# Rebalancing the first feed-forward block: five plain gate/up pairs instead of six, with the Activation engine's opening schedule tidied and a constant renamed

A Trainium2 kernel in raw Bass, reviewed for correctness before it was run.

## The reference

~~~python
import jax, jax.numpy as jnp
from jax import lax
import numpy as np
D_MODEL = 1024
BATCH = 1
SEQ = 512
DEPTH = 1
MEM_LEN = 256
FOX_HEADS = 8
FOX_HEAD_DIM = 64
DSA_HEADS = 8
DSA_HEAD_DIM = 64
IDX_HEADS = 8
IDX_DIM = 64
MEM_HEADS = 4
MEM_HEAD_DIM = 128
BRANCH_WIDTH = 512
N_BRANCHES = 3
D_FF = 2816
ROPE_THETA = 10000.0
Q_BLOCK = 128
TOPK_MAX = 256
EPS = 1e-6
SPLIT_SIZES = (
    BRANCH_WIDTH, BRANCH_WIDTH, BRANCH_WIDTH,
    FOX_HEADS,
    BRANCH_WIDTH, DSA_HEAD_DIM, DSA_HEAD_DIM,
    IDX_HEADS * IDX_DIM, IDX_DIM, IDX_HEADS,
    BRANCH_WIDTH,
    N_BRANCHES * D_MODEL,
)
SPLIT_POINTS = tuple(int(v) for v in np.cumsum(SPLIT_SIZES)[:-1])
D_IN = int(sum(SPLIT_SIZES))
def rmsnorm(x, g):
    xf = x.astype(jnp.float32)
    y = xf * lax.rsqrt(jnp.mean(xf * xf, axis=-1, keepdims=True) + EPS)
    return (y * g.astype(jnp.float32)).astype(x.dtype)
def swiglu(x, w_gate, w_up, w_down):
    return (jax.nn.silu(x @ w_gate) * (x @ w_up)) @ w_down
def rope_tables(positions, dim, dtype):
    inv_freq = ROPE_THETA ** (-jnp.arange(0, dim, 2, dtype=jnp.float32) / dim)
    ang = positions.astype(jnp.float32)[..., None] * inv_freq
    return jnp.cos(ang)[:, :, None, :].astype(dtype), jnp.sin(ang)[:, :, None, :].astype(dtype)
def rope(x, cos, sin):
    x1, x2 = jnp.split(x, 2, axis=-1)
    return jnp.concatenate([x1 * cos - x2 * sin, x2 * cos + x1 * sin], axis=-1)
def to_blocks(a):
    B, S = a.shape[:2]
    return a.reshape((B, S // Q_BLOCK, Q_BLOCK) + a.shape[2:]).swapaxes(0, 1)
def from_blocks(a):
    nb, B, Q = a.shape[:3]
    return a.swapaxes(0, 1).reshape((B, nb * Q) + a.shape[3:])
def fox_attention(q, k, v, logf):
    B, S, H, hd = q.shape
    c = jnp.cumsum(logf, axis=1)
    c_keys = c.transpose(0, 2, 1)
    key_pos = jnp.arange(S)
    scale = hd ** -0.5
    def block(args):
        qi, ci, bi = args
        qpos = bi * Q_BLOCK + jnp.arange(Q_BLOCK)
        s = jnp.einsum('bqhd,bkhd->bhqk', qi, k).astype(jnp.float32) * scale
        s = s + ci.transpose(0, 2, 1)[..., None] - c_keys[:, :, None, :]
        s = jnp.where(key_pos[None, :] <= qpos[:, None], s, -jnp.inf)
        p = jax.nn.softmax(s, axis=-1)
        return jnp.einsum('bhqk,bkhd->bqhd', p.astype(v.dtype), v)
    out = lax.map(block, (to_blocks(q), to_blocks(c), jnp.arange(S // Q_BLOCK)))
    return from_blocks(out).reshape(B, S, H * hd)
def dsa_attention(q, k, v, iq, ik, iw, k_sel):
    B, S, H, hd = q.shape
    key_pos = jnp.arange(S)
    scale = hd ** -0.5
    gather = jax.vmap(lambda a, i: a[i])
    def block(args):
        qi, iqi, iwi, bi = args
        qpos = bi * Q_BLOCK + jnp.arange(Q_BLOCK)
        sc = jnp.einsum('bqhd,bkd->bqhk', iqi, ik).astype(jnp.float32)
        score = jnp.einsum('bqh,bqhk->bqk', iwi.astype(jnp.float32), jax.nn.relu(sc))
        score = jnp.where((key_pos[None, :] <= qpos[:, None])[None], score, -jnp.inf)
        _, idx = lax.top_k(score, k_sel)
        valid = idx <= qpos[None, :, None]
        ks = gather(k, idx)
        vs = gather(v, idx)
        s = jnp.einsum('bqhd,bqkd->bqhk', qi, ks).astype(jnp.float32) * scale
        s = jnp.where(valid[:, :, None, :], s, -jnp.inf)
        p = jax.nn.softmax(s, axis=-1)
        return jnp.einsum('bqhk,bqkd->bqhd', p.astype(vs.dtype), vs)
    out = lax.map(block, (to_blocks(q), to_blocks(iq), to_blocks(iw), jnp.arange(S // Q_BLOCK)))
    return from_blocks(out).reshape(B, S, H * hd)
def memory_attention(q, km, vm):
    B, S, H, hd = q.shape
    s = jnp.einsum('bshd,bmhd->bhsm', q, km).astype(jnp.float32) * hd ** -0.5
    p = jax.nn.softmax(s, axis=-1)
    return jnp.einsum('bhsm,bmhd->bshd', p.astype(vm.dtype), vm).reshape(B, S, H * hd)
def first_inputs(seed: int = 0) -> dict:
    key = jax.random.key(seed)
    ks = jax.random.split(key, 24)
    f32 = jnp.float32
    def w(k, shape, fan_in):
        return jax.random.normal(k, shape, f32) * fan_in ** -0.5
    def gain(k, shape):
        return 1.0 + 0.02 * jax.random.normal(k, shape, f32)
    L = DEPTH
    return {
        "x": jax.random.normal(ks[0], (BATCH, SEQ, D_MODEL), f32),
        "mem": jax.random.normal(ks[1], (BATCH, MEM_LEN, D_MODEL), f32),
        "positions": jnp.broadcast_to(jnp.arange(SEQ, dtype=jnp.int32), (BATCH, SEQ)),
        "ffn1_norm": gain(ks[2], (L, D_MODEL)),
        "ffn1_w_gate": w(ks[3], (L, D_MODEL, D_FF), D_MODEL),
        "ffn1_w_up": w(ks[4], (L, D_MODEL, D_FF), D_MODEL),
        "ffn1_w_down": w(ks[5], (L, D_FF, D_MODEL), D_FF),
        "mix_norm": gain(ks[6], (L, D_MODEL)),
        "mem_norm": gain(ks[7], (L, D_MODEL)),
        "w_in": w(ks[8], (L, D_MODEL, D_IN), D_MODEL),
        "b_forget": 3.0 + 0.5 * jax.random.normal(ks[9], (L, FOX_HEADS), f32),
        "fox_q_norm": gain(ks[10], (L, FOX_HEAD_DIM)),
        "fox_k_norm": gain(ks[11], (L, FOX_HEAD_DIM)),
        "dsa_q_norm": gain(ks[12], (L, DSA_HEAD_DIM)),
        "dsa_k_norm": gain(ks[13], (L, DSA_HEAD_DIM)),
        "mem_q_norm": gain(ks[14], (L, MEM_HEAD_DIM)),
        "mem_k_norm": gain(ks[15], (L, MEM_HEAD_DIM)),
        "w_mem_kv": w(ks[16], (L, D_MODEL, 2 * BRANCH_WIDTH), D_MODEL),
        "w_branch": w(ks[17], (L, N_BRANCHES, BRANCH_WIDTH, D_MODEL), BRANCH_WIDTH),
        "w_out": w(ks[18], (L, D_MODEL, D_MODEL), D_MODEL),
        "ffn2_norm": gain(ks[19], (L, D_MODEL)),
        "ffn2_w_gate": w(ks[20], (L, D_MODEL, D_FF), D_MODEL),
        "ffn2_w_up": w(ks[21], (L, D_MODEL, D_FF), D_MODEL),
        "ffn2_w_down": w(ks[22], (L, D_FF, D_MODEL), D_FF),
    }
def first_block(x, mem, positions, ffn1_norm, ffn1_w_gate, ffn1_w_up, ffn1_w_down, mix_norm,
              mem_norm, w_in, b_forget, fox_q_norm, fox_k_norm, dsa_q_norm, dsa_k_norm,
              mem_q_norm, mem_k_norm, w_mem_kv, w_branch, w_out, ffn2_norm, ffn2_w_gate,
              ffn2_w_up, ffn2_w_down):
    B, S, D = x.shape
    M = mem.shape[1]
    k_sel = min(TOPK_MAX, S // 4)
    cos, sin = rope_tables(positions, DSA_HEAD_DIM, x.dtype)
    cos_i, sin_i = rope_tables(positions, IDX_DIM, x.dtype)
    h = x
    for l in range(DEPTH):
        h = h + 0.5 * swiglu(rmsnorm(h, ffn1_norm[l]), ffn1_w_gate[l], ffn1_w_up[l], ffn1_w_down[l])
        u = rmsnorm(h, mix_norm[l])
        (fq, fk, fv, ff, dq, dk, dv, iq, ik, iw, mq, g) = jnp.split(u @ w_in[l], SPLIT_POINTS, axis=-1)
        fq = rmsnorm(fq.reshape(B, S, FOX_HEADS, FOX_HEAD_DIM), fox_q_norm[l])
        fk = rmsnorm(fk.reshape(B, S, FOX_HEADS, FOX_HEAD_DIM), fox_k_norm[l])
        fv = fv.reshape(B, S, FOX_HEADS, FOX_HEAD_DIM)
        logf = jax.nn.log_sigmoid(ff.astype(jnp.float32) + b_forget[l].astype(jnp.float32))
        o_a = fox_attention(fq, fk, fv, logf)
        dq = rope(rmsnorm(dq.reshape(B, S, DSA_HEADS, DSA_HEAD_DIM), dsa_q_norm[l]), cos, sin)
        dk = rope(rmsnorm(dk[:, :, None, :], dsa_k_norm[l]), cos, sin)[:, :, 0, :]
        iq = rope(iq.reshape(B, S, IDX_HEADS, IDX_DIM), cos_i, sin_i)
        ik = rope(ik[:, :, None, :], cos_i, sin_i)[:, :, 0, :]
        iw = iw * (IDX_HEADS ** -0.5 * IDX_DIM ** -0.5)
        o_b = dsa_attention(dq, dk, dv, iq, ik, iw, k_sel)
        km, vm = jnp.split(rmsnorm(mem, mem_norm[l]) @ w_mem_kv[l], 2, axis=-1)
        km = rmsnorm(km.reshape(B, M, MEM_HEADS, MEM_HEAD_DIM), mem_k_norm[l])
        vm = vm.reshape(B, M, MEM_HEADS, MEM_HEAD_DIM)
        mq = rmsnorm(mq.reshape(B, S, MEM_HEADS, MEM_HEAD_DIM), mem_q_norm[l])
        o_c = memory_attention(mq, km, vm)
        branches = jnp.stack([o_a, o_b, o_c], axis=2)
        proj = jnp.einsum('bsnw,nwd->bsnd', branches, w_branch[l])
        gates = jax.nn.sigmoid(g.reshape(B, S, N_BRANCHES, D))
        h = h + jnp.sum(gates * proj, axis=2) @ w_out[l]
        h = h + 0.5 * swiglu(rmsnorm(h, ffn2_norm[l]), ffn2_w_gate[l], ffn2_w_up[l], ffn2_w_down[l])
    return h
D_MIX = D_MODEL
C_CONV = D_MIX // 2
C_POOL = D_MIX - C_CONV
CONV_HEADS = 8
CONV_WIDTH = 31
POOL_WINDOWS = (2, 4, 8, 16)
N_POOL_GROUPS = len(POOL_WINDOWS)
POOL_GROUP = C_POOL // N_POOL_GROUPS
D_IN_2 = 2 * C_CONV + C_POOL
D_FF_2 = ((8 * D_MODEL // 3 + 255) // 256) * 256
RMS_EPS = 1e-6
LN_EPS = 1e-5
def rmsnorm_2(x, g):
    xf = x.astype(jnp.float32)
    y = xf * lax.rsqrt(jnp.mean(xf * xf, axis=-1, keepdims=True) + RMS_EPS)
    return (y * g.astype(jnp.float32)).astype(x.dtype)
def layernorm(x, g, b):
    xf = x.astype(jnp.float32)
    mu = jnp.mean(xf, axis=-1, keepdims=True)
    var = jnp.mean(jnp.square(xf - mu), axis=-1, keepdims=True)
    y = (xf - mu) * lax.rsqrt(var + LN_EPS)
    return (y * g.astype(jnp.float32) + b.astype(jnp.float32)).astype(x.dtype)
def conformer_conv_group(a, gate, w_dw, b_dw, ln_g, ln_b):
    u = a * jax.nn.sigmoid(gate)
    k = w_dw.astype(u.dtype)[:, None, :]
    v = lax.conv_general_dilated(
        u, k, window_strides=(1,), padding=[(CONV_WIDTH - 1, 0)],
        dimension_numbers=("NWC", "WIO", "NWC"),
        feature_group_count=C_CONV) + b_dw.astype(u.dtype)
    v = layernorm(v, ln_g, ln_b)
    return jax.nn.silu(v)
def multiscale_pool_group(p, w_pool, s_pool):
    seq = p.shape[1]
    pos = jnp.arange(seq)
    outs = []
    for i, w in enumerate(POOL_WINDOWS):
        seg = p[..., i * POOL_GROUP:(i + 1) * POOL_GROUP].astype(jnp.float32)
        cs = jnp.cumsum(seg, axis=1)
        lag = jnp.pad(cs, ((0, 0), (w, 0), (0, 0)))[:, :seq]
        cnt = jnp.minimum(pos + 1, w).astype(jnp.float32)[None, :, None]
        y = ((cs - lag) / cnt - seg).astype(p.dtype)
        outs.append(jnp.einsum("bsg,gh->bsh", y, w_pool[i]))
    return jnp.concatenate(outs, axis=-1) * s_pool
def swiglu_2(x, w_gate, w_up, w_down):
    return (jax.nn.silu(x @ w_gate) * (x @ w_up)) @ w_down
def second_inputs(seed: int = 0) -> dict:
    key = jax.random.key(seed)
    ks = jax.random.split(key, 20)
    f = jnp.float32
    n = lambda k, s, sc: jax.random.normal(k, s, f) * sc
    return {
        "x": jax.random.normal(ks[0], (BATCH, SEQ, D_MODEL), f),
        "g_mix": 1.0 + n(ks[1], (DEPTH, D_MODEL), 0.05),
        "w_in": n(ks[2], (DEPTH, D_MODEL, D_IN_2), D_MODEL ** -0.5),
        "b_in": n(ks[3], (DEPTH, D_IN_2), 0.02),
        "w_dw": n(ks[4], (DEPTH, CONV_WIDTH, C_CONV), CONV_WIDTH ** -0.5),
        "b_dw": n(ks[5], (DEPTH, C_CONV), 0.02),
        "ln_g": 1.0 + n(ks[6], (DEPTH, C_CONV), 0.05),
        "ln_b": n(ks[7], (DEPTH, C_CONV), 0.02),
        "w_pool": n(ks[8], (DEPTH, N_POOL_GROUPS, POOL_GROUP, POOL_GROUP), POOL_GROUP ** -0.5),
        "s_pool": 1.0 + n(ks[9], (DEPTH, C_POOL), 0.1),
        "w_out": n(ks[10], (DEPTH, D_MIX, D_MODEL), D_MIX ** -0.5),
        "g_ffn": 1.0 + n(ks[11], (DEPTH, D_MODEL), 0.05),
        "w_gate": n(ks[12], (DEPTH, D_MODEL, D_FF_2), D_MODEL ** -0.5),
        "w_up": n(ks[13], (DEPTH, D_MODEL, D_FF_2), D_MODEL ** -0.5),
        "w_down": n(ks[14], (DEPTH, D_FF_2, D_MODEL), D_FF_2 ** -0.5),
        "g_final": 1.0 + n(ks[15], (D_MODEL,), 0.05),
    }
def second_block(x, g_mix, w_in, b_in, w_dw, b_dw, ln_g, ln_b, w_pool, s_pool,
              w_out, g_ffn, w_gate, w_up, w_down, g_final):
    h = x
    for l in range(DEPTH):
        xn = rmsnorm_2(h, g_mix[l])
        z = xn @ w_in[l] + b_in[l]
        a = z[..., :C_CONV]
        gate = z[..., C_CONV:2 * C_CONV]
        p = z[..., 2 * C_CONV:]
        y_conv = conformer_conv_group(a, gate, w_dw[l], b_dw[l], ln_g[l], ln_b[l])
        y_pool = multiscale_pool_group(p, w_pool[l], s_pool[l])
        y = jnp.concatenate([y_conv, y_pool], axis=-1)
        h = h + y @ w_out[l]
        h = h + swiglu_2(rmsnorm_2(h, g_ffn[l]), w_gate[l], w_up[l], w_down[l])
    return rmsnorm_2(h, g_final)
def setup_inputs(seed=0):
    out = dict(first_inputs(seed))
    for name, value in second_inputs(seed + 1).items():
        if name != "x":
            out[name + "_2"] = value
    return out
def reference(
    x, mem, positions, ffn1_norm, ffn1_w_gate, ffn1_w_up, ffn1_w_down, mix_norm, mem_norm, w_in,
    b_forget, fox_q_norm, fox_k_norm, dsa_q_norm, dsa_k_norm, mem_q_norm, mem_k_norm, w_mem_kv,
    w_branch, w_out, ffn2_norm, ffn2_w_gate, ffn2_w_up, ffn2_w_down, g_mix_2, w_in_2, b_in_2,
    w_dw_2, b_dw_2, ln_g_2, ln_b_2, w_pool_2, s_pool_2, w_out_2, g_ffn_2, w_gate_2, w_up_2,
    w_down_2, g_final_2,
):
    x = first_block(
        x, mem, positions, ffn1_norm, ffn1_w_gate, ffn1_w_up, ffn1_w_down, mix_norm, mem_norm,
        w_in, b_forget, fox_q_norm, fox_k_norm, dsa_q_norm, dsa_k_norm, mem_q_norm, mem_k_norm,
        w_mem_kv, w_branch, w_out, ffn2_norm, ffn2_w_gate, ffn2_w_up, ffn2_w_down,
    )
    return second_block(
        x, g_mix_2, w_in_2, b_in_2, w_dw_2, b_dw_2, ln_g_2, ln_b_2, w_pool_2, s_pool_2, w_out_2,
        g_ffn_2, w_gate_2, w_up_2, w_down_2, g_final_2,
    )
_drawn_inputs = setup_inputs
def setup_inputs(seed=0):
    import zlib
    import numpy as np
    out = dict(_drawn_inputs(seed))
    spreads = {}
    factors = {'ffn1_norm': 4.72,
     'mix_norm': 4.511,
     'mem_norm': 8.0,
     'fox_q_norm': 8.0,
     'fox_k_norm': 8.0,
     'dsa_q_norm': 8.0,
     'dsa_k_norm': 8.0,
     'mem_q_norm': 8.0,
     'mem_k_norm': 8.0,
     'ffn2_norm': 6.614,
     'b_in_2': 38.186,
     'b_dw_2': 20.163,
     'ln_g_2': 84.683,
     'ln_b_2': 200.0,
     'g_mix_2': 8.0,
     's_pool_2': 8.0,
     'g_ffn_2': 8.0}
    for name, (base, spread) in spreads.items():
        noise = np.random.default_rng([zlib.crc32(name.encode()), seed]).standard_normal(out[name].shape)
        drawn = base * np.exp(spread * noise) if base else spread * noise
        out[name] = __import__('jax').numpy.asarray(drawn.astype(out[name].dtype))
    for name, factor in factors.items():
        out[name] = (out[name] * factor).astype(out[name].dtype)
    return out
~~~

## The kernel before

This version passed the check below.

Parts that the change does not touch are left out, as marked.

~~~python
from contextlib import ExitStack
import numpy as np
import concourse.bass as bass
from concourse import mybir
ALU = mybir.AluOpType
ACT = mybir.ActivationFunctionType
F32 = mybir.dt.float32
F32R = mybir.dt.float32r
BF16 = mybir.dt.bfloat16
I32 = mybir.dt.int32
P = 128
D = 1024
S = 512
MEM = 256
DK = D // P
BW = 512
BK = BW // P
HEADS = 8
HD = 64
MHEADS = 4
FF = 2816
FC = FF // P
QB = S // P
TOPK = min(256, S // 4)
TAPS = 31
WINDOWS = (2, 4, 8, 16)
PADW = WINDOWS[-1]
EPS = 1e-6
LN_EPS = 1e-5
MASKED = -1.0e30
TAKEN = -3.0e38
TURN_RAD = float(2 * np.pi)
TURN_1S = (6.28125, 0.0019378662109375, -2.562999725341797e-06, 3.968374517882012e-09)
ROUNDER = 1.5 * 2.0 ** 23
PI_BELOW = 3.1415925
RING = 4
LEAD = 2
FIRST = ((0, slice(0, 2 * P)), (0, slice(2 * P, 4 * P)), (1, slice(0, 4 * P)), (0, slice(4 * P, 8 * P)),
         (1, slice(4 * P, 8 * P)))
FIRST_AT = (0, 2, 3, 4, 6)
DVE_LOWS = 4
WARM = 7
IN_STEPS = (["ik"] + ["fq"] * 4 + ["fk"] * 4 + ["iq", "mq", "iq", "dq"] + ["fv", "km", "vm", "dq"] * 3
            + ["fv", "km", "vm", "dk", "mq", "iq", "mq", "mq", "iq"])
GATES = 3 * DK
PLAINS = {"g1": 6, "g2": 5, "g3": 5}
HALF = S // 2
ND_OF, E_OF, NF_OF, NG_OF, B21, B22, B11, B12 = range(8)
N_GU, N_DN, N_IN, N_BR, N_WO, N_IN2, N_WO2 = 2 * FC, FC, len(IN_STEPS) + GATES, 12, 8, 12, 8
U_GU1 = 0
U_DN1 = U_GU1 + N_GU
U_IN = U_DN1 + N_DN
U_BR = U_IN + N_IN
U_WO = U_BR + N_BR
U_GU2 = U_WO + N_WO
U_DN2 = U_GU2 + N_GU
U_IN2 = U_DN2 + N_DN
U_WO2 = U_IN2 + N_IN2
U_GU3 = U_WO2 + N_WO2
U_DN3 = U_GU3 + N_GU
UNITS = U_DN3 + N_DN
STACK = 4
BLOCK = P // STACK
STACKED = (1, 2, 3)
CONV_BLOCKS = len(STACKED) * STACK
TAP_GROUPS = (TAPS + STACK) // STACK
VEC_COLS = {}
for _name, _n in (("ffn1_norm", 8), ("mix_norm", 8), ("mem_norm", 8), ("ffn2_norm", 8), ("g_mix_2", 8),
                  ("g_ffn_2", 8), ("g_final_2", 8), ("fox_q_norm", 1), ("fox_k_norm", 1), ("dsa_q_norm", 1),
                  ("dsa_k_norm", 1), ("mem_q_norm", 1), ("mem_k_norm", 1), ("b_forget", HEADS), ("b_in_2", 12),
                  ("w_dw_2", 2 * TAPS), ("w_taps_2", CONV_BLOCKS * TAP_GROUPS), ("b_dw_2", 4), ("ln_g_2", 4), ("ln_b_2", 4), ("s_pool_2", 4),
                  ("inv_freq", 1), ("pool_inv", len(WINDOWS) * PADW)):
    VEC_COLS[_name] = (sum(n for _, n in VEC_COLS.values()), _n)
NV = sum(n for _, n in VEC_COLS.values())
IN2_STEPS = ["a", "s"] * 4 + ["p"] * 4
WINDOW_OF = (3, 2, 1, 0)
CONV_AFTER = {6: 1, 8: 2, 9: 3}
FIRST_GROUP = {1: 2, 2: 0, 3: 0}
DVE_TAPS = {0: TAPS, 1: STACK * FIRST_GROUP[1] - 1}
STEP_TAPS = {"a": 5, "s": 5, "p": 0}
ITEMS = ([("idx", h, q, (q + 1) * P) for q in range(1, QB) for h in range(HEADS)]
         + [("fox", 2 * c + i, q, (q + 1) * P) for c in range(HEADS // 2) for q in range(QB) for i in range(2)]
         + [("dsa", 2 * c + i, q, (q + 1) * P) for c in range(HEADS // 2) for q in range(QB) for i in range(2)]
         + [("mem", h, q, MEM) for h in range(MHEADS) for q in range(QB)])
N_IDX = sum(it[0] == "idx" for it in ITEMS)
PAIRS, IDX_PAIRS = len(ITEMS) // 2, N_IDX // 2
TURN_LAG, WEIGH_LAG = 1, 2
ROUNDS = TOPK // 8
FLUSH = 3
FILLS = ([14, 14, 20] + [{"idx": 12, "fox": 10, "dsa": 10, "mem": 8}[ITEMS[2 * p][0]] for p in range(PAIRS)]
         + [0] * WEIGH_LAG)
BETWEEN = 3
GATE_MM = 3 * DK
POOL_HALF = [(k, m) for ks, ms in (((7, 6), (2, 3, 6, 7)), ((5, 4), (2, 3, 6, 7)), ((7, 6, 5, 4), (4, 5)),
                                   ((7, 6, 5, 4), (0, 1))) for k in ks for m in ms]
def gate_steps():
    done, out = 0, []
    for n, k in enumerate(FILLS):
        done += k
        while len(out) < GATES and done >= GATE_MM * (len(out) + 1):
            out.append(n - FLUSH)
    return out + [PAIRS + WEIGH_LAG - 1] * (GATES - len(out))
GATE_STEP = gate_steps()
LAST_READ = [next(n for n in range(len(FILLS)) if sum(FILLS[:n + 1]) >= GATE_MM * (GATES - 1) + 3 * k + 3) - FLUSH
             for k in range(DK)]
def build(nc, T):
    ctx = ExitStack()
    with ctx:
        base = [16512]
        def at(name, shape, dt, offset=None):
            size = int(np.prod(shape[1:])) * 4
            if offset is None:
                offset = base[0]
                base[0] += size + (-size) % 32
            return nc.alloc_sbuf_tensor_at(name, shape, dt, offset=offset)
        raw_at = base[0]
# ... lines 117 to 219 left out
        bank = [ctx.enter_context(nc.psum_tensor(f"bank{i}", [P, S], F32)) for i in range(8)]
        sems = {}
        def sem(name):
            if name not in sems:
                sems[name] = ctx.enter_context(nc.semaphore(name))
# ... lines 225 to 235 left out
        NORM = ("fq", "fk", "dk", "dq", "mq", "km")
        ROPE = ("iq", "ik", "dq", "dk")
        TURN = ("fv", "vm", "ik", "dk")
        INPUTS = ("ffn1", "mix", "ffn2", "mix2", "ffn3", "final")
        NORMS = ("ffn1", "mix", "mem", "ffn2", "mix2", "ln", "ffn3", "final")
# ... lines 241 to 269 left out
        SPLITS = {}
# ... lines 271 to 275 left out
        LAST = max(SPLITS) + 1
        POOL_SQUARES = 5
        POOL_OUT = 2
        STORES = (2, 3, 4, 5, 0, 6, 7, 1)
        FINAL_ADDS = 1
        MEM_STEP = 0
        SEARCH0 = HEADS // 2
        FORGET_STEP = 9
        GAIN = {"ffn1": "ffn1_norm", "ffn2": "ffn2_norm", "ffn3": "g_ffn_2"}
# ... lines 285 to 290 left out
        def before(name, count):
            return ("g1", "g2", "g3").index(name) * count
        def pairs_before(name, count):
            return count * sum(FC - PLAINS[s] for s in ("g1", "g2", "g3")[:before(name, 1)])
        def halves_of(tile):
            return tile.rearrange("p (a n) -> p a n", n=HALF)
# ... lines 297 to 306 left out
        def _(sp):
            def first_x(m):
                sp.dma_start(h[:, m, :], T["x_t"][:, m, :]).then_inc(sem(f"x_loaded{m}"), 16)
            def constant(dst, src):
                sp.dma_start(dst[:, :], T[src]).then_inc(sem("constants_loaded"), 16)
            def first_weights(part):
                u, cols = FIRST[part]
                sp.dma_start(raw[:, u, cols], T["weights"][u, :, cols]
                             ).then_inc(raw_loaded[u] if part >= 3 else sem(f"first_raw{part}"), 16)
            first_weights(0)
            first_x(0)
# ... lines 318 to 358 left out
        def _(pool):
# ... lines 360 to 381 left out
            def gate_up_lows(name, first, u0):
                plain, mixed = PLAINS[name], FC - PLAINS[name]
                def pair_low(q, i=None):
                    def at(n, step):
# ... lines 386 to 416 left out
            pool.wait_ge(sem("squares_totalled"), DK - 1)
            gate_up_lows("g1", DVE_LOWS, U_GU1)
            low_parts(U_DN1, U_IN + 2)
            add_squares("mix")
# ... lines 421 to 441 left out
            add_squares("ffn2")
            gate_up_lows("g2", U_GU2 + 2, U_GU2)
            low_parts(U_DN2, U_IN2 + 2)
            add_squares("mix2")
# ... lines 446 to 457 left out
            add_squares("ffn3")
            gate_up_lows("g3", U_GU3 + 2, U_GU3)
            low_parts(U_DN3, UNITS)
            add_squares("final")
# ... lines 462 to 466 left out
        def _(pe):
# ... lines 468 to 495 left out
            def pair_start(name, u0, out0, out1):
                for k in range(DK + 3):
                    for unit, out, c in ((u0, out0, k), (u0 + 1, out1, k - 3)):
# ... lines 499 to 503 left out
                        else:
                            for part, (of, cols) in enumerate(FIRST):
                                if of == unit and cols.start == c * P:
                                    pe.wait_ge(sem("first_low"), part + 1)
                        if unit == u0:
                            pe.wait_ge(sem("input_low"), fed(name, c))
# ... lines 510 to 530 left out
            def gate_up(name, feed, u0):
                plain, mixed = PLAINS[name], FC - PLAINS[name]
                pair_start(feed, u0, bank[0][:, :], bank[1][:, :])
                if feed == "ffn1":
# ... lines 535 to 574 left out
            def first_product(name, up):
                plain = PLAINS[name]
                pe.wait_ge(sem("xmix_low"), before(name, 4) + 4)
                pe.wait_ge(sem("ff_hidden"), before(name, FC) + plain - 1)
                pe.wait_ge(sem("quarter_low"), pairs_before(name, 1) + 1)
                mixed_product(bank[2 * (plain % 2)][:, 0:HALF], wh[:, up % RING, 0:S], quarter_low, B11).then_inc(sem("products"), 1)
            def mixed_pair(name, p, u, i=None):
                def at(n, step):
                    return n if i is None else i * (2 * step) + n
                plain, mixed = PLAINS[name], FC - PLAINS[name]
                up, gate, b = u % RING, (u + 1) % RING, 2 * ((plain + p) % 2)
                first, second = slice(0, HALF), slice(HALF, S)
# ... lines 587 to 693 left out
            for _ in range(WARM):
                pe.matmul(bank[7][:, 0:MEM], km[:, 0, 0:P], km[:, 0, :], start=True, stop=True)
            gate_up("g1", "ffn1", U_GU1)
            down("g1", U_DN1)
            def gate_products():
                for g in range(GATES):
# ... lines 700 to 702 left out
                    for k in range(DK):
                        for part in range(3):
                            if k == 0 and part == 0:
                                pe.wait_ge(low_done, u + 1)
                                if g >= 2:
                                    pe.wait_ge(sem("gates_out"), g - 1)
                            w = slice(k * P, (k + 1) * P)
                            mm = pe.matmul(bank[g % 2][:, :], (wl if part == 1 else wh)[:, u % RING, w],
                                           (xl if part == 2 else xh)[:, k, :],
                                           start=(k == 0 and part == 0), stop=(k == DK - 1 and part == 2))
                            if k == DK - 1 and part == 2:
                                mm.then_inc(unit_done, 1)
                            elif g == GATES - 1 and part == 2:
                                mm.then_inc(sem("input_read"), 1)
                            yield
# ... lines 718 to 732 left out
            def scores(p):
# ... lines 734 to 740 left out
                size = ext // parts
                for part in range(parts):
                    for n in (2 * p, 2 * p + 1):
                        left, right = score_operands(n)
                        cols = slice(part * size, part * size + size)
                        last = part == parts - 1
                        mm = pe.matmul(score_banks[n % 3][:, cols], left, right[:, cols], start=True,
                                       stop=not (kind == "fox" and last))
# ... lines 749 to 842 left out
            spread_last("wo", U_WO + N_WO - 2, (mgh[:, DK - 2, :], mgl[:, DK - 2, :]), (mgh[:, DK - 1, :], mgl[:, DK - 1, :]))
            gate_up("g2", "ffn2", U_GU2)
            down("g2", U_DN2)
            def conv_taps(c):
                pe.wait_ge(sem(f"stacked_low{c}"), 16 * STACK * STACK // 2)
# ... lines 848 to 922 left out
            spread_last("wo2", U_WO2 + 6, (wo2_high[:, 2, :], wo2_low[:, 2, :]), (wo2_high[:, 3, :], wo2_low[:, 3, :]))
            gate_up("g3", "ffn3", U_GU3)
            down("g3", U_DN3)
            pe.wait_ge(sem("residual_added"), added("final", 4))
            def last_sums(square, first, last):
# ... lines 928 to 950 left out
        def _(act):
# ... lines 952 to 1037 left out
                            act.wait_ge(sem("in_roped"), k - 2)
                        half = HD // 2
                        for to in range(0, HD if kind in ("dk", "ik") else P, half):
                            of = to + (half if to % HD == 0 else -half)
                            mm = act.copy(halves[k % 2][to:to + half, :], t_in[i % 4][of:of + half, :])
                        mm.then_inc(sem("in_rotated"), 1)
                    if j == FORGET_STEP + 8:
                        act.wait_ge(sem("forget_out"), 1)
                        act.dma_start(T["forget_sums"], cum[0:HEADS, :]).then_inc(sem("forget_stored"), 16)
                    for t, step in ((ki, 0), (kd, IN_STEPS.index("dk"))):
                        if j == step + 4:
                            act.wait_ge(sem("in_roped"), upto_step(IN_STEPS, ROPE, step))
                            act.dma_start(t[HD:P, :], t[0:HD, :]).then_inc(sem("shared_keys"), 16)
            def gate_up(name, feed_name, u0):
                plain, mixed = PLAINS[name], FC - PLAINS[name]
                def silu(c):
                    act.wait_ge(sem("ff_gate"), before(name, FC) + c + 1)
                    act.activation(tiles[c % 2][:, :], tiles[c % 2][:, :], ACT.Silu).then_inc(sem("ff_silu"), 1)
                def mixed_input(k):
                    act.wait_ge(sem("xmix_made"), before(name, 4) + k + 1)
                    act.copy(xmix[k][:, :, 0:HALF], xsum[k % 3][:, 0:7, :]).then_inc(sem("xmix_high"), 1)
                def copy_product(dst, src, at):
                    act.wait_ge(sem("products"), pairs_before(name, 5) + at)
                    act.copy(dst, src).then_inc(sem("copied"), 1)
                def sum_high(dst, src, at):
                    act.wait_ge(sem("sums"), pairs_before(name, 4) + at)
                    act.copy(dst, src).then_inc(sem("sum_high"), 1)
                def silu_pair(p, i=None):
                    def at(n, step):
                        return n if i is None else i * (2 * step) + n
                    b = bank[2 * ((plain + p) % 2)]
                    act.wait_ge(unit_done, at(u0 + 2 * (plain + p) + 2, 2))
                    act.wait_ge(sem("ff_gate"), at(before(name, FC) + plain + p + 1, 1))
                    act.activation(b[:, :], b[:, :], ACT.Silu, scale=-1.0).then_inc(sem("ff_silu"), 1)
                def frame(p, i=None):
                    def at(n, step):
                        return n if i is None else i * (2 * step) + n
                    u, c, b = u0 + 2 * (plain + p) + 2, p % 2, 2 * ((plain + p) % 2)
                    more = i is not None or p < mixed - 1
                    gate = (u + 1) % RING
                    high(u, i=i)
                    if p >= 0:
                        copy_product(copies[:, c, 1, :], bank[b][:, 0:HALF], at(5 * p + 2, 5))
                        copy_product(copies[:, c, 2, :], bank[b + 1][:, HALF:S], at(5 * p + 3, 5))
                    if more:
                        act.wait_ge(raw_loaded[gate], at(16 * ((u + 1) // RING + 1), 8))
                        act.wait_ge(unit_done, at(u + 1 - RING + 1, 2))
                        act.copy(wh[:, gate, S:2 * S], raw[:, gate, S:2 * S]).then_inc(high_done, 1)
                        sum_high(sum_h[0][:, :], sums[0][:, :], at(4 * p + 5, 4))
                        sum_high(sum_h[1][:, :], sums[1][:, :], at(4 * p + 6, 4))
                        sum_high(wh[:, gate, 0:S], raw[:, gate, 0:S], at(4 * p + 7, 4))
                        if p >= 0:
                            copy_product(copies[:, 1 - c, 0, :], bank[2 - b][:, 0:HALF], at(5 * p + 5, 5))
                            act.wait_ge(sem("products"), pairs_before(name, 5) + at(5 * p + 6, 5))
                        sum_high(sum_h[2][:, :], sums[2 + (p + 1) % 2][:, :], at(4 * p + 8, 4))
                    else:
                        high(u + 1)
                if u0:
                    high(u0 + 2)
                    high(u0 + 3)
                    feed_root(feed_name, bank[4])
                    high(u0 + 4)
                    silu(0)
                    high(u0 + 5)
                    mixed_input(0)
                    high(u0 + 6)
                    mixed_input(1)
                    silu(1)
                    high(u0 + 7)
                    mixed_input(2)
                    if plain > 4:
                        high(u0 + 8)
                    mixed_input(3)
                    silu(2)
                    if plain > 4:
                        high(u0 + 9)
                        silu(3)
                    if plain > 5:
                        high(u0 + 10)
                        high(u0 + 11)
                        silu(4)
                else:
                    feed_root(feed_name, bank[4])
                    high(6)
                    silu(0)
                    high(7)
                    mixed_input(0)
                    silu(1)
                    mixed_input(1)
                    high(8)
                    mixed_input(2)
                    high(9)
                    silu(2)
                    high(10)
                    mixed_input(3)
                    silu(3)
                    high(11)
                    silu(4)
                frame(-1)
                copy_product(copies[:, 0, 0, :], bank[2 * (plain % 2)][:, 0:HALF], 1)
                silu(plain - 1)
                looped = mixed // 2 * 2 - 2
                with act.Fori(0, looped // 2) as i:
                    for c in range(2):
                        frame(c, i)
                        silu_pair(c, i)
                for p in range(looped, mixed):
                    frame(p)
                    if p == mixed - 1:
                        for f in range(4):
                            hidden_split(name, f)
                    silu_pair(p)
            def hidden_split(name, f):
                plain, mixed = PLAINS[name], FC - PLAINS[name]
                act.wait_ge(sem("ff_hidden"), before(name, FC) + (plain + f + 1 if f < mixed else f - mixed + 1))
                act.copy(hidden_high(f), hidden(f)).then_inc(sem("ff_high"), 1)
            def rotary_tables():
                act.wait_ge(sem("angles"), 1)
                act.activation(turns[:, :], ang[:, :], ACT.Abs).then_inc(sem("act_own"), 1)
                act.activation(sin[:, :], ang[:, :], ACT.Sin).then_inc(sem("sine"), 1)
                act.wait_ge(sem("act_own"), 1)
                act.activation(cos[:, :], turns[:, :], ACT.Sin, bias=eps[:, 2:3], scale=-1.0
                               ).then_inc(sem("sine"), 1)
            def down(name, u0, loads=(), between=None):
                for f in range(FC - 2):
                    after(u0 + f)
                    if f == 0:
                        act.wait_ge(unit_done, u0)
                    for j in ((2 * f + 4, 2 * f + 5) if f < 2 else (f + 6,) if f + 6 < FC else ()):
                        hidden_split(name, j)
                    if f == 1 and between:
                        between()
                for dst, src, name in loads:
                    act.dma_start(dst, T[src]).then_inc(sem(name), 16)
                after(u0 + FC - 2)
            act.dma_start(vec[:, 0:DK], T["vectors"][:, 0:DK]).then_inc(sem("gains_loaded"), 16)
            for m in (1, 3):
                act.dma_start(h[:, m, :], T["x_t"][:, m, :]).then_inc(sem(f"x_loaded{m}"), 16)
            for m in range(DK):
                if m in FIRST_AT:
                    part = FIRST_AT.index(m)
                    u, cols = FIRST[part]
                    act.wait_ge(raw_loaded[u] if part >= 3 else sem(f"first_raw{part}"), 16)
                    act.copy(wh[:, u, cols], raw[:, u, cols]).then_inc(high_done if part >= 3 else sem("first_high"), 1)
                if m == 0:
                    act.wait_ge(sem("gains_loaded"), 16)
                act.wait_ge(sem(f"x_loaded{m}"), 16)
                feed_high("ffn1_norm", m)
            high(2)
            act.wait_ge(sem("eps_set"), 4)
            act.wait_ge(sem("vectors_loaded"), 16)
# ... lines 1189 to 1193 left out
            high(5)
            gate_up("g1", "ffn1", U_GU1)
            down("g1", U_DN1, ((mem_in[:, :, :], "mem_t", "mem_loaded"), (tri[:, :], "triangle", "triangle_loaded")),
                 rotary_tables)
            feed("mix", "mix_norm", U_IN - 1)
# ... lines 1199 to 1280 left out
            feed("ffn2", "ffn2_norm", U_GU2 - 1)
            gate_up("g2", "ffn2", U_GU2)
            down("g2", U_DN2, ((wpool[:, :, :], "pool_weights", "pool_weights_loaded"),))
            feed("mix2", "g_mix_2", U_IN2 - 1)
            def stack(c):
# ... lines 1286 to 1344 left out
            feed("ffn3", "g_ffn_2", U_GU3 - 1)
            gate_up("g3", "ffn3", U_GU3)
            down("g3", U_DN3)
            act.activation(root[:, 0, 0:1], eps[:, 0:1], ACT.Sqrt).then_inc(sem("act_own"), 1)
            act.wait_ge(sem("act_own"), 4)
# ... lines 1350 to 1359 left out
        def _(dve):
# ... lines 1361 to 1414 left out
            def gate_up(name, feed_name, u0):
                plain, mixed = PLAINS[name], FC - PLAINS[name]
                def plain_taken(c):
                    p = c % 2
# ... lines 1419 to 1601 left out
                                                 in1=norm_banks[k % 2][0:m, 0:n], op0=ALU.mult, op1=ALU.mult
                                                 ).then_inc(sem("in_normed"), 1)
                    i = j - 3
                    if i >= 0 and IN_STEPS[i] in ROPE:
                        k, kind, c = upto_step(IN_STEPS, ROPE, i), IN_STEPS[i], chunk_of(IN_STEPS, i)
                        m = HD if kind in ("dk", "ik") else P
                        t = t_in[i % 4][0:m, :]
                        out = {"iq": iq[:, c, :], "dq": dq[:, c, :], "ik": ki[0:HD, :], "dk": kd[0:HD, :]}[kind]
                        dve.wait_ge(sem("in_rotated"), k)
                        dve.tensor_tensor(halves[k % 2][0:m, :], halves[k % 2][0:m, :], sin[0:m, :], ALU.mult)
                        own(dve.tensor_tensor(t, t, cos[0:m, :], ALU.mult))
                        dve.tensor_tensor(out, t, halves[k % 2][0:m, :], ALU.add).then_inc(sem("in_roped"), 1)
                    m = j - MEM_STEP
                    for m in ((0, 1) if m == 2 else (m - 2,) if 4 <= m < DK + 2 else ()):
                        dve.wait_ge(sem("mem_high"), m + 1)
                        dve.scalar_tensor_tensor(out=mem_l[:, m, :], in0=mem_in[:, m, :], scalar=v("mem_norm", m),
                                                 in1=mem_h[:, m, :].bitcast(F32), op0=ALU.mult, op1=ALU.subtract
                                                 ).then_inc(sem("mem_low"), 1)
                    i = j - 1
                    if 0 <= i < n_steps and IN_STEPS[i] in NORM:
                        k, n = upto_step(IN_STEPS, NORM, i), tokens(IN_STEPS[i])
                        dve.wait_ge(sem("in_rooted"), k)
                        root_k = norm_banks[k % 2][:, 0:n]
                        dve.reciprocal(root_k, root_k).then_inc(sem("in_inverse"), 1)
                    if j == FORGET_STEP:
                        dve.wait_ge(sem("forget_ln"), 1)
                        dve.scalar_tensor_tensor(out=forget[:, 0].rearrange("p b h -> p (b h)"),
                                                 in0=forget[:, 0].rearrange("p b h -> p (b h)"), scalar=0.0,
                                                 in1=forget[:, 1].rearrange("p b h -> p (b h)"),
                                                 op0=ALU.min, op1=ALU.subtract).then_inc(sem("forget_logs"), 1)
                    if j == FORGET_STEP + 6:
                        dve.wait_ge(sem("forget_summed"), 1)
                        dve.tensor_scalar(cum[0:HEADS, :], bank[6][0:HEADS, :], -1.0, None, ALU.mult).then_inc(sem("forget_out"), 1)
                    m = j - MEM_STEP
                    if m == 12:
                        dve.wait_ge(sem("norm_spread"), nth("mem"))
                        dve.tensor_copy(mem_rstd[:, :], bank[6][:, 0:MEM]).then_inc(sem("mem_factor"), 1)
                        dve.wait_ge(sem("mem_factor"), 1)
            dve.memset(km[:, 0, :], 0.0).then_inc(sem("zeroed"), 1)
            for c, val in enumerate((EPS, LN_EPS, float(np.pi / 2), 1.0)):
                dve.memset(eps[:, c:c + 1], val).then_inc(sem("eps_set"), 1)
            def first_low(u, cols):
                dve.tensor_tensor(wl[:, u, cols], raw[:, u, cols], wh[:, u, cols].bitcast(F32), ALU.subtract
                                  ).then_inc(sem("first_low"), 1)
            for m in range(DK):
                if m in FIRST_AT:
                    part = FIRST_AT.index(m)
                    if part >= 3:
                        dve.wait_ge(high_done, part - 2)
                    else:
                        dve.wait_ge(sem("first_high"), part + 1)
                    first_low(*FIRST[part])
                if m == 0:
                    dve.wait_ge(sem("gains_loaded"), 16)
                low("ffn1", "ffn1_norm", m)
            dve.wait_ge(high_done, 3)
            first_low(2, slice(0, DK * P))
            factor("ffn1")
            gate_up("g1", "ffn1", U_GU1)
            split_hidden("g1", 4, 8)
            dve.wait_ge(sem("constants_loaded"), 16 * 4)
            dve.tensor_copy(ident_h[:, :], ident[:, :])
            dve.wait_ge(sem("vectors_loaded"), 16)
            for name, scale in (("fox_q_norm", HD ** -0.5), ("dsa_q_norm", HD ** -0.5), ("mem_q_norm", P ** -0.5)):
                own(dve.tensor_scalar(v(name), v(name), scale, None, ALU.mult))
            dve.wait_ge(sem("positions_loaded"), 16)
            own(dve.tensor_copy(turns[:, :], pos[:, :]))
            own(dve.tensor_scalar(ang[:, :], turns[:, :], v("inv_freq"), None, ALU.mult))
            own(dve.tensor_scalar(turns_raw[:, :], ang[:, :], 1.0 / TURN_RAD, ROUNDER, ALU.mult, ALU.add))
            own(dve.tensor_scalar(turns[:, :], turns_raw[:, :], -ROUNDER, None, ALU.add))
            for part in TURN_1S:
                own(dve.scalar_tensor_tensor(out=ang[:, :], in0=turns[:, :], scalar=-part, in1=ang[:, :],
                                             op0=ALU.mult, op1=ALU.add))
            dve.tensor_scalar(ang[:, :], ang[:, :], PI_BELOW, -PI_BELOW, ALU.min, ALU.max
                              ).then_inc(sem("angles"), 1)
            dve.wait_ge(sem("sine"), 2)
            split_hidden("g1", 8, FC)
            for to in range(0, P, HD):
                half = slice(to, to + HD // 2)
                dve.tensor_scalar(sin[half, :], sin[half, :], -1.0, None, ALU.mult).then_inc(sem("sine_signed"), 1)
            feed("mix", "mix_norm", "g1", U_IN - 1, 0.5)
            factor("mix")
            dve.wait_ge(sem("sine_signed"), P // HD)
            dve.tensor_copy(bd_r[:, :], bd[:, :]).then_inc(sem("ones_rounded"), 1)
            dve.tensor_copy(ones_r[:, :], ones[:, :]).then_inc(sem("ones_rounded"), 1)
            stepped()
            def kept(q):
                return sel[:, sel_at[q]:sel_at[q] + (q + 1) * P]
            def search(r):
                q, r = 1 + r // ROUNDS, r % ROUNDS
                own(dve.max(mx8[:, :], kept(q)))
                own(dve.match_replace(kept(q), mx8[:, :], kept(q), TAKEN))
                if r == ROUNDS - 1:
                    own(dve.tensor_scalar(kept(q), kept(q), TAKEN / 2, MASKED, ALU.is_gt, ALU.mult))
            def shift(n):
                kind, hd, q, ext = ITEMS[n]
                s, c = n - N_IDX, n % 4
                if kind == "fox":
                    add = fbias[hd % 4][:, 0:ext]
                    dve.wait_ge(sem(f"bias_loaded{hd % 4}"), 16 * (hd // 4 + 1))
                elif kind == "dsa":
                    add = kept(q) if q else cmask[:, S - P:S]
                else:
                    add = cmask[:, 0:ext]
                dve.wait_ge(sem("scores"), n + 1)
                if s >= 4:
                    dve.wait_ge(sem("turned"), s - 3)
                dve.tensor_tensor_reduce(soft[n % 4][:, 0:ext], score_banks[n % 3][:, 0:ext], add, -1.0, 3.0e38,
                                         ALU.add, ALU.min, stat[:, 0, c:c + 1]).then_inc(sem("shifted"), 1)
            def normalise(n):
                ext, s, c = ITEMS[n][3], n - N_IDX, n % 4
                dve.wait_ge(sem("exped"), s + 1)
                if s >= 4:
                    dve.wait_ge(sem("probs"), s - 3)
                dve.reciprocal(stat[:, 2, c:c + 1], stat[:, 1, c:c + 1]).then_inc(sem("sum_inverse"), 1)
            dve.wait_ge(sem("in_roped"), upto_step(IN_STEPS, ROPE, 99))
            dve.wait_ge(sem("in_normed"), upto_step(IN_STEPS, NORM, 99))
            dve.wait_ge(sem("in_turned_out"), upto_step(IN_STEPS, TURN, 99))
            dve.tensor_copy(mask_h[:, :], cmask[:, S - P:S]).then_inc(sem("mask_rounded"), 1)
            pending = []
            for p in range(LAST + 1):
                for n in (2 * p, 2 * p + 1):
                    if n < N_IDX:
                        kind, hd, q, ext = ITEMS[n]
                        dve.wait_ge(sem("relu_done"), n + 1)
                        dve.scalar_tensor_tensor(out=kept(q), in0=soft[n % 4][:, 0:ext], scalar=iw[:, q, hd:hd + 1],
                                                 in1=kept(q) if hd else cmask[:, S - ext:S],
                                                 op0=ALU.mult, op1=ALU.add).then_inc(sem("idx_added"), 1)
                        dve.wait_ge(sem("idx_added"), n + 1)
                    elif n < len(ITEMS):
                        shift(n)
                if SEARCH0 <= p < SEARCH0 + (QB - 1) * ROUNDS // 2:
                    search(2 * (p - SEARCH0))
                    search(2 * (p - SEARCH0) + 1)
                for n in (2 * p, 2 * p + 1):
                    if N_IDX <= n < len(ITEMS):
                        normalise(n)
                for c in pending:
                    dve.wait_ge(sem("out_high"), c + 1)
                    hi, lo_ = chunk_parts(c)
                    dve.tensor_tensor(lo_, chunk_home(c), hi.bitcast(F32), ALU.subtract
# ... lines 1743 to 1766 left out
            factor("ffn2")
            gate_up("g2", "ffn2", U_GU2)
            split_hidden("g2", 4, FC)
            dve.wait_ge(unit_done, U_DN2 + 18)
            own(dve.tensor_tensor(ident_stack[:, :], ident[:, 0:BLOCK], ident[:, BLOCK:2 * BLOCK], ALU.add))
# ... lines 1772 to 1784 left out
            dve.wait_ge(sem("diagonals_built"), 1)
            feed("mix2", "g_mix_2", "g2", U_IN2 - 1, 0.5)
            factor("mix2")
            def windows(i):
# ... lines 1789 to 1882 left out
            factor("ffn3")
            gate_up("g3", "ffn3", U_GU3)
            split_hidden("g3", 4, FC)
            def last_residual():
                dve.wait_ge(unit_done, UNITS)
                dve.scalar_tensor_tensor(out=h[:, DK - 1, :], in0=bank[DK - 1][:, :], scalar=1.0,
                                         in1=h[:, DK - 1, :], op0=ALU.mult, op1=ALU.add
                                         ).then_inc(sem("residual_added"), 1)
            feed("final", None, "g3", UNITS - 1, 1.0, parts=False, count=DK - 1)
            dve.wait_ge(sem("input_square"), fed("final", POOL_SQUARES))
            dve.wait_ge(sem("squares_added"), squares("final"))
# ... lines 1894 to 1934 left out
def vectors(a):
# ... lines 1936 to 1942 left out
    for name in ("fox_q_norm", "fox_k_norm", "dsa_q_norm", "dsa_k_norm"):
        put(name, np.tile(a[name][0], 2)[:, None])
# ... lines 1945 to 1953 left out
    put("inv_freq", np.tile(inverse_frequencies(), 4)[:, None])
# ... lines 1955 to 1969 left out
def kernel(**inputs):
# ... lines 1971 to 1973 left out
    stream = np.concatenate([
        gate_up_units(a["ffn1_w_gate"][0], a["ffn1_w_up"][0], PLAINS["g1"]), row_units(a["ffn1_w_down"][0]),
        in_units(a["w_in"][0], a["w_mem_kv"][0]), branch_units(a["w_branch"][0]), row_units(a["w_out"][0]),
        gate_up_units(a["ffn2_w_gate"][0], a["ffn2_w_up"][0], PLAINS["g2"]), row_units(a["ffn2_w_down"][0]),
        pair_units(a["w_in_2"][0]), mixed_units(a["w_out_2"][0]),
        gate_up_units(a["w_gate_2"][0], a["w_up_2"][0], PLAINS["g3"]), row_units(a["w_down_2"][0]),
    ])
    arrays = {
# ... lines 1982 to 1990 left out
    T = {n: nc.dram_tensor(n, x.shape, mybir.dt.from_np(x.dtype), kind="ExternalInput").ap()
         for n, x in arrays.items()}
    T["out_t"] = nc.dram_tensor("out_t", (P, DK, S), F32, kind="ExternalOutput").ap()
    T["forget_sums"] = nc.dram_tensor("forget_sums", (HEADS, S), F32, kind="Internal").ap()
# ... lines 1995 to 1999 left out
~~~

## The change

The gate/up phase of each feed-forward block runs a few pairs as plain split products and the rest as "mixed" pairs with fewer block products. The change gives `g1` the same five plain pairs that `g2` and `g3` already use, so one more pair takes the cheaper mixed path and all three blocks share one shape. With every block at five, the `plain > 4` and `plain > 5` branches in the Activation engine's opening become straight code. The range-reduction constants get a clearer name.

~~~diff
--- before.py
+++ after.py
@@ -29,9 +29,9 @@
 LN_EPS = 1e-5
 MASKED = -1.0e30
 TAKEN = -3.0e38
 TURN_RAD = float(2 * np.pi)
-TURN_1S = (6.28125, 0.0019378662109375, -2.562999725341797e-06, 3.968374517882012e-09)
+TURN_PARTS = (6.28125, 0.0019378662109375, -2.562999725341797e-06, 3.968374517882012e-09)
 ROUNDER = 1.5 * 2.0 ** 23
 PI_BELOW = 3.1415925
 RING = 4
 LEAD = 2
@@ -42,9 +42,9 @@
 WARM = 7
 IN_STEPS = (["ik"] + ["fq"] * 4 + ["fk"] * 4 + ["iq", "mq", "iq", "dq"] + ["fv", "km", "vm", "dq"] * 3
             + ["fv", "km", "vm", "dk", "mq", "iq", "mq", "mq", "iq"])
 GATES = 3 * DK
-PLAINS = {"g1": 6, "g2": 5, "g3": 5}
+PLAINS = {"g1": 5, "g2": 5, "g3": 5}
 HALF = S // 2
 ND_OF, E_OF, NF_OF, NG_OF, B21, B22, B11, B12 = range(8)
 N_GU, N_DN, N_IN, N_BR, N_WO, N_IN2, N_WO2 = 2 * FC, FC, len(IN_STEPS) + GATES, 12, 8, 12, 8
 U_GU1 = 0
@@ -1104,19 +1104,13 @@
                     mixed_input(1)
                     silu(1)
                     high(u0 + 7)
                     mixed_input(2)
-                    if plain > 4:
-                        high(u0 + 8)
+                    high(u0 + 8)
                     mixed_input(3)
                     silu(2)
-                    if plain > 4:
-                        high(u0 + 9)
-                        silu(3)
-                    if plain > 5:
-                        high(u0 + 10)
-                        high(u0 + 11)
-                        silu(4)
+                    high(u0 + 9)
+                    silu(3)
                 else:
                     feed_root(feed_name, bank[4])
                     high(6)
                     silu(0)
@@ -1668,9 +1662,9 @@
             own(dve.tensor_copy(turns[:, :], pos[:, :]))
             own(dve.tensor_scalar(ang[:, :], turns[:, :], v("inv_freq"), None, ALU.mult))
             own(dve.tensor_scalar(turns_raw[:, :], ang[:, :], 1.0 / TURN_RAD, ROUNDER, ALU.mult, ALU.add))
             own(dve.tensor_scalar(turns[:, :], turns_raw[:, :], -ROUNDER, None, ALU.add))
-            for part in TURN_1S:
+            for part in TURN_PARTS:
                 own(dve.scalar_tensor_tensor(out=ang[:, :], in0=turns[:, :], scalar=-part, in1=ang[:, :],
                                              op0=ALU.mult, op1=ALU.add))
             dve.tensor_scalar(ang[:, :], ang[:, :], PI_BELOW, -PI_BELOW, ALU.min, ALU.max
                               ).then_inc(sem("angles"), 1)
~~~

## The check

The check is the build for the chip, then a run in the instruction-level simulator with its race detector on. The run must end, and the outputs must be finite and agree with the reference within bounds. The ways it can end:

A. it passes
B. a data race: two accesses to the same memory (SBUF, PSUM or DRAM) that nothing orders, a PSUM bank conflict among them
C. a semaphore race: a wait that different increments can meet, or an increment or clear that is not ordered with a wait and can change what the wait sees
D. deadlock or hang: instructions wait on each other for ever, whether the build finds the cycle, the simulator stops, or the run times out
E. NaN or inf turns up in an output or on the way
F. wrong values: finite, but they differ from the reference by more than the check allows
G. a read of memory that was never written or still holds another tile's data, or an access out of bounds
H. the build refuses the kernel: no space, an operand or instruction that the hardware rules do not allow, or a check of the builder such as low-precision accumulation
I. the chip stops the program with an error

## The review, before the run

**Activation opening for `g1` (highest risk).** `gate_up` on `act` has two openings. The `if u0:` one serves `g2` and `g3`. The `else:` one serves only `g1`, since `U_GU1 = 0`. The change edits only the first. The `else:` opening still ends with `high(9)`, `silu(2)`, `high(10)`, `mixed_input(3)`, `silu(3)`, `high(11)`, `silu(4)`.

With `plain = 6` that was right. Units 0 to 11 were plain, `frame(-1)` began at `u = u0 + 2 * (plain + p) + 2 = 12`, and the last call was `silu(5)`.

With `plain = 5`, units 10 and 11 are the first mixed pair. `frame(-1)` now has `u = 10` and `gate = 3`, and the closing `silu(plain - 1)` is `silu(4)`. So the stream becomes `high(10)`, `high(11)`, `silu(4)`, then `high(10)` again, unit 11's half copy, and `silu(4)` again. The edited `u0` opening stops at `high(u0 + 9)` and `silu(3)`, which is what five plain pairs need.

**`wh` slot 2.** The first `high(10)` raises `high_done`; by the one-per-unit convention the count becomes 11. That releases whoever forms unit 10's low part from `raw` and `wh`. The frame's `high(10)` then rewrites `wh[:, 2, :]`. The waits expected in it are `raw_loaded[2]` at 48 and `unit_done` at 7, both already met. The waits between the two copies, `ff_gate` 5 apart (`xmix_made`, `ff_gate` 4, unit 11's load, `unit_done` 8), reach no further than PE finishing unit 7. That needs unit 7's low part, not unit 10's. Nothing orders the low reader before the second write.

**`raw` slot 3.** The frame copies only `raw[:, gate, S:2 * S]` early. It takes `raw[:, gate, 0:S]` after `sums` reaches `4 * p + 7`, so that half is evidently replaced by a sum. The stray `high(11)` reads the whole row without waiting on `sums`, so it can meet the sum's write.

**`tiles[0]`.** The second `silu(4)` rewrites this tile in place. `ff_silu` = 5, from the first call, already lets DVE consume it. In between, the copy after the frame waits on `products`, but of `ff_hidden` `first_product` needs only `>= plain - 1 = 4`. Pair 4's read is therefore not covered. If the second pass wins, SiLU is applied twice.

**Counts afterwards.** `high_done` runs two ahead and `ff_silu` one ahead. `wait_ge` on low parts and gate products would pass before the matching copy or activation. These are more unordered accesses, including `silu_pair` writing a PSUM bank that DVE reads.

**Deadlock.** Surplus increments starve no `wait_ge`. `high(11)` needs unit 7 done, and the first `silu(4)` needs only `ff_gate` 5 from plain pair 4. A hang would need DVE to wait on `frame(-1)` before that increment. DVE's body is hidden, so a small chance remains.

**Semaphore race.** The visible increments of `high_done` and `ff_silu` all come from Activation, in order. The counts are wrong, but rival increments are not the cause.

**Checked and safe.**
- `g2`/`g3`: with `plain = 5`, the straight code issues the same instructions as the old conditionals.
- Trips: `mixed = 17`, `looped = 14`, seven loop trips and three tail frames, as in `g2` and `g3`.
- Bases: `pairs_before` derives from `PLAINS`.
- Bank parity: `2 * (plain % 2)` is derived, and bank 2 is drained by the `ff_hidden >= 4` wait.
- Host packing: `gate_up_units(..., PLAINS["g1"])` follows the table.
- `TURN_PARTS`: definition and visible use are both renamed, with the same values.
- Build: no shape, dtype or allocation changes in the visible code.

**Least trusted place:** the tail of the `else:` opening, `high(10)` … `high(11)`, `silu(4)`, followed by `frame(-1)` and `silu(plain - 1)`. The duplicated work is certain. A happens-before detector should stop on it before any output is compared.

A 2%, B 80%, C 3%, D 7%, E 1%, F 5%, G 1%, H 1%, I 0%

Forecast: B

## The result

The version failed with a data race.

~~~text
RaceCondition: Single-core race (core 0)
WRITE(raw_weights_49) without proper synchronization with prior op READ(raw_weights_49) which is Activation instruction #43, but this WRITE is only synchronized with Activation instructions through #42.
Prior Instruction I-9036 : ACT TensorCopy wait:S[unit_done]>=8 out=[dt.float32r@weights_high_51_set+3072:[[4096, 128], [1, 1024]]] in=[dt.float32@raw_weights_49_set+3072:[[4096, 128], [1, 1024]]]  update:S[high_done]++1
Current Instruction I-11708 : DVE TensorTensor out=[dt.float32@raw_weights_49_set+3072:[[4096, 128], [1, 512]]] in=[dt.float32@raw_weights_49_set+3072:[[4096, 128], [1, 512]], dt.float32@raw_weights_49_set+2048:[[4096, 128], [1, 512]]] op=AluOpType.add  update:S[sums]++1
~~~

## The repair

A later version passed the same check. Against the failing version:

~~~diff
--- before.py
+++ after.py
@@ -1116,23 +1116,20 @@
                     silu(0)
                     high(7)
                     mixed_input(0)
                     silu(1)
                     mixed_input(1)
                     high(8)
                     mixed_input(2)
                     high(9)
                     silu(2)
-                    high(10)
                     mixed_input(3)
                     silu(3)
-                    high(11)
-                    silu(4)
                 frame(-1)
                 copy_product(copies[:, 0, 0, :], bank[2 * (plain % 2)][:, 0:HALF], 1)
                 silu(plain - 1)
                 looped = mixed // 2 * 2 - 2
                 with act.Fori(0, looped // 2) as i:
                     for c in range(2):
                         frame(c, i)
                         silu_pair(c, i)
                 for p in range(looped, mixed):
~~~

## Why

**The fault.** `PLAINS["g1"]` went from 6 to 5, but only the `if u0:` opening of the Activation `gate_up` was edited. `g1` runs with `U_GU1 = 0`, so it takes the `else:` opening. That opening still listed `high(10)`, `high(11)` and `silu(4)`, which stand there for six plain pairs.

With five plain pairs, units 0 to 9 are plain and units 10 and 11 are the first mixed pair. `frame(-1)` computes `u = 0 + 2 * (5 - 1) + 2 = 10` and `gate = 11 % 4 = 3`. So those two units were handled twice, first as plain units and then as a mixed pair.

**How the message arises.** The prior instruction is an Activation copy of 1024 elements from raw offset 3072, which is slot 3. It waits for `unit_done` at 8 and increments `high_done`. That fits the stray `high(11)`: 11 − 4 + 1 = 8, and 11 % 4 = 3. The frame's own early copy of that slot reads only `raw[:, gate, S:2 * S]`, 512 elements from the second half.

The current instruction is a DVE add. It writes the first 512 elements of raw slot 3, reads those elements and the first 512 of slot 2, and increments `sums`. It replaces the first half of unit 11 with the sum of the first halves of units 10 and 11.

In the frame, Activation reads that half only after the add: `sum_high(wh[:, gate, 0:S], raw[:, gate, 0:S], at(4 * p + 7, 4))`, which for `p = -1` waits for `sums` at 3. So the mixed schedule has no earlier Activation read of this half of unit 11 for DVE to wait for. The stray `high(11)` adds one.

In code order the stray call stands after `silu(3)` and before `silu(4)` and `frame(-1)`. The tool found the add ordered after Activation instructions only through #42, while the read is #43. That is a write after an unordered read.

**The repair.** It deletes `high(10)`, `high(11)` and `silu(4)` from the `else:` opening and nothing else. Deleting `high(11)` removes the read that raced. Deleting the other two removes duplicates of the same kind. `frame(-1)` already does `high(10)`, and two lines further on stands `silu(plain - 1)`, which is `silu(4)`. Left in alone, `high(10)` would copy unit 10 twice and leave `high_done` ahead of the work it counts.

This is a cure. The extra instructions are gone, units 10 and 11 and the SiLU of pair 4 are no longer handled twice, and `PLAINS["g1"]` stays at 5. The later version passed the same check.

**What has nothing to do with it.** The rename to `TURN_PARTS` and the straightened `u0` opening both remain in the passing version. The new value 5 is sound once the opening agrees with it.

**Not settled.** The DVE lines holding the add and its waits are left out, so which wait gave the ordering through #42 is not shown. That #42 is `silu(3)` is only likely, from its place just before `high(11)`. No run removes the three lines one at a time. What `high(10)` or `silu(4)` alone would have done is not run.

## On a chip

Harm is likely, though not run on a chip. The code makes the opening's `silu(4)` wait for `ff_gate` 5, which DVE raises only after its own `frame(-1)`, and that waits for `sum_high` from Activation's `frame(-1)`, which stands behind this `silu(4)`, so the two engines would wait on each other. This rests on the code, and on the Trainium skill's "Trainium Architecture — The Big Picture", which says that engines run independently and that unsynchronised access to the same memory is a real hazard.

## The review in hindsight

The forecast was right, and the review named the reported accesses: the stray `high(11)` "reads the whole row without waiting on `sums`, so it can meet the sum's write". The deciding step was to notice that `g1` alone takes the `else:` opening, and then to compute `u = 10` and `gate = 3` for `frame(-1)`, which shows units 10 and 11 handled twice.

One real flaw is the ranking and the certainty. The review put `wh` slot 2 first and stated "Nothing orders the low reader before the second write", although the code that forms the low parts is left out. The run does not show whether that claim is true. The raw slot 3 conflict rested more on printed lines, though the body of `high` and the DVE write are left out too: a full-row `high(11)` against a frame that takes `raw[:, gate, 0:S]` only after `sums`. That one deserved the lead, and it is what the tool reported.

## What to carry to other kernels

When a count in a table changes, list every hand-unrolled prologue that spells the old count out, and check each branch of each one, not only the branch that tests the count. For each branch, compute the first index that the steady-state code takes up and compare it with the last index the prologue handled; they must meet with neither overlap nor gap. A duplicated step can race even if it only reads its source: here an extra copy read a buffer that another engine then overwrote in place, and nothing ordered that write after it.
